# A change to a kernel

A Trainium2 kernel in raw Bass. Each change is traced through the code before it is run; then its result is given, and at the end why.

## The inputs

From the reference program:

~~~python
D_MODEL = 1024
BATCH = 1
SEQ = 256
DEPTH = 1
NSA_HEADS = 8
NSA_KV_GROUPS = 2
NSA_HEAD_DIM = 64
NSA_HEADS_PER_GROUP = NSA_HEADS // NSA_KV_GROUPS
NSA_WIDTH = NSA_HEADS * NSA_HEAD_DIM
NSA_KV_WIDTH = NSA_KV_GROUPS * NSA_HEAD_DIM
CMP_LEN = 32
CMP_STRIDE = 16
SLC_LEN = 64
SLC_TOPN = 16
WINDOW = 512
Q_BLOCK = 128
ROPE_THETA = 500000.0
ROPE_DIM = NSA_HEAD_DIM // 4
HG_HEADS = 4
HG_KEY_DIM = 128
HG_VAL_DIM = 128
HG_WIDTH = HG_HEADS * HG_VAL_DIM
HG_CHUNK = 64
N_GROUPS = 4
EXPERTS_PER_GROUP = 8
N_EXPERTS = N_GROUPS * EXPERTS_PER_GROUP
TOP_K_IN_GROUP = 2
D_FF_EXPERT = 512
RMS_EPS = 1e-6
NEG_INF = -1e30
FORCE_SCORE = 1e4
IN_SPLITS = [NSA_WIDTH, 6 * NSA_KV_WIDTH, 3 * NSA_HEADS,
             HG_HEADS * HG_KEY_DIM, HG_HEADS * HG_KEY_DIM, HG_WIDTH, HG_WIDTH, 2 * D_MODEL]
IN_COLS = sum(IN_SPLITS)
D_MIX = D_MODEL
D_ATTN = D_MIX // 2
D_SSM = D_MIX - D_ATTN
ATTN_HEADS = 4
ATTN_QK_DIM = D_ATTN // (2 * ATTN_HEADS)
ATTN_V_DIM = D_ATTN // ATTN_HEADS
def setup_inputs(seed=0):
    out = dict(first_inputs(seed))
    for name, value in second_inputs(seed + 1).items():
        if name != "x":
            out[name + "_2"] = value
    return out
def setup_inputs(seed=0):
    import zlib
    import numpy as np
    out = dict(_drawn_inputs(seed))
    spreads = {}
    factors = {'attn_norm': 4.212,
     'cmp_pos': 3.187,
     'hg_norm': 3.736,
     'b_grp': 8.0,
     'b_rtr': 7.124,
     'final_norm': 4.387,
     'b_ada_2': 3.291,
     'norm1_g_2': 8.0,
     'lq1_2': 6.937,
     'lk1_2': 5.326,
     'lk2_2': 5.032,
     'subln_g_2': 64.0,
     'ssm_a_re_2': 64.0,
     'ssm_a_im_2': 43.472,
     'ssm_log_dt_2': 47.2,
     'ssm_b_re_2': 58.976,
     'ssm_b_im_2': 64.0,
     'ssm_c_re_2': 54.888,
     'ssm_c_im_2': 53.912,
     'b_glu_2': 177.66,
     'norm2_g_2': 19.895,
     'b_router_2': 49.611,
     'b1_2': 33.774,
     'b2_2': 200.0,
     'final_g_2': 175.103,
     'ffn_norm': 2.928}
    for name, (base, spread) in spreads.items():
        noise = np.random.default_rng([zlib.crc32(name.encode()), seed]).standard_normal(out[name].shape)
        drawn = base * np.exp(spread * noise) if base else spread * noise
        out[name] = jnp.asarray(drawn.astype(out[name].dtype))
    for name, factor in factors.items():
        out[name] = (out[name] * factor).astype(out[name].dtype)
    return out
~~~

## The kernel

This version passes the check below. Parts that the changes do not touch are left out, as marked.

~~~python
import numpy as np
import concourse.bass as bass
from concourse import mybir
from contextlib import ExitStack
F32 = mybir.dt.float32
I32 = mybir.dt.int32
ALU = mybir.AluOpType
ACT = mybir.ActivationFunctionType
AX = mybir.AxisListType
T, D = 256, 1024
NT = T // 128
KC = D // 128
# ... lines 13 to 24 left out
WIDTHS = [("ident", 128), ("ones", 128), ("iota", 64), ("fours", 34), ("before", 128), ("causal", 128),
# ... lines 26 to 34 left out
def constants():
# ... lines 36 to 40 left out
    put("ident", np.eye(128))
# ... lines 42 to 70 left out
def bass_block_pair(nc, A, out):
    top = ExitStack()
    with top:
        def sbuf(ctx, name, shape, dt=F32):
            return ctx.enter_context(nc.sbuf_tensor(name, shape, dt))
# ... lines 76 to 78 left out
        def S(name):
            if name not in sems:
                sems[name] = cleared.pop() if cleared else top.enter_context(nc.semaphore(name))
            return sems[name]
# ... lines 83 to 92 left out
        X = sbuf(top, "X", [128, NT, D])
        hn = sbuf(top, "hn", [128, NT, KC, 128])
        hT = sbuf(top, "hT", [128, KC, T])
        grow = sbuf(top, "grow", [128, D])
        st = sbuf(top, "st", [128, 8])
        junk = sbuf(top, "junk", [128, D])
# ... lines 99 to 109 left out
        ps = top.enter_context(nc.psum_tensor("ps", [128, 8, 512], F32))
# ... lines 111 to 113 left out
        ident = K("ident")
# ... lines 115 to 235 left out
        class Norm:
            def __init__(self, tag, raw=False):
# ... lines 238 to 241 left out
                else:
                    self.sq = S(tag + "_squares")
                    self.hn = S(tag + "_normed")
                self.sd, self.rt = S(tag + "_variance"), S(tag + "_root")
                self.tr, self.ev = S(tag + "_transposed"), S(tag + "_hT")
            def act_root(self, a):
                a.wait_ge(self.sd, 1)
                nc.scalar.activation(st[:, 2:4], st[:, 2:4], ACT.Sqrt).then_inc(self.rt, 1)
            def act(self, a):
                self.act_root(a)
                self.act_copies(a)
            def act_copies(self, a):
                for t in range(KC):
                    if t % 2 == 0:
                        a.wait_ge(self.tr, t // 2 + 1)
                        nc.scalar.activation(hT[:, t:t + 2, :].rearrange("p t q -> p (t q)"), ps[:, t // 2, :],
                                             ACT.Copy).then_inc(self.ev, 1)
            def act_ready(self):
                nc.scalar.activation(st[:, 6:7], K("eps"), ACT.Sqrt)
            def part(self, ap, h):
                return ap.rearrange("q (p t) -> q p t", t=KC)[:, :, 4 * h:4 * h + 4]
            def act_square(self, a, i, h, scratch):
                a.wait_ge(self.sum, 2 * i + h + 1)
                a.wait_ge(self.sd, self.squares)
                nc.scalar.activation(scratch.rearrange("q (p t) -> q p t", t=4), self.part(X[:, i, :], h), ACT.Square,
                                     accum_out=st[:, i:i + 1]).then_inc(self.sd, 1)
                self.squares += 1
                if h == 0:
                    a.wait_ge(self.sd, self.squares)
                    nc.scalar.activation(st[:, 7:8], st[:, i:i + 1], ACT.Identity, scale=1.0 / D, bias=K("eps")).then_inc(self.sd, 1)
                    self.squares += 1
            def act_sqrt(self, a, i):
                a.wait_ge(self.sd, self.squares)
                nc.scalar.activation(st[:, 2 + i:3 + i], st[:, i:i + 1], ACT.Sqrt, scale=1.0 / D, bias=st[:, 7:8]).then_inc(self.rt, 1)
            def dve_root(self, v, i):
                v.wait_ge(self.rt, i + 1)
                nc.vector.reciprocal(st[:, 4 + i:5 + i], st[:, 2 + i:3 + i]).then_inc(self.iv, 1)
                v.wait_ge(self.iv, i + 1)
            def act_normed(self, a, i):
                a.wait_ge(self.iv, i + 1)
                nc.scalar.activation(hn[:, i].rearrange("q t p -> q p t"), X[:, i, :].rearrange("q (p t) -> q p t", t=KC), ACT.Copy,
                                     scale=st[:, 4 + i:5 + i])
            def act_turned(self, a, i, h, banks, xT):
                a.wait_ge(self.tr, 2 * i + h + 1)
                nc.scalar.activation(xT[:, 4 * h:4 * h + 4, i * 128:i * 128 + 128],
                                     ps[:, banks[i][h], :].rearrange("p (t q) -> p t q", t=4), ACT.Copy).then_inc(self.ev, 1)
            def pe_turn(self, pe, i, h, banks):
                pe.wait_ge(self.sum, 2 * i + h + 1)
                for t in range(4 * h, 4 * h + 4):
                    ins = nc.tensor.transpose(ps[:, banks[i][h], (t % 4) * 128:(t % 4) * 128 + 128],
                                              X[:, i, :].rearrange("q (p t) -> q t p", t=KC)[:, t, :], ident)
                ins.then_inc(self.tr, 1)
            def pe_logits(self, pe, i, h, q_lg, xT, wr, nr, logits):
                pe.wait_ge(self.ev, 2 * i + h + 1)
# ... lines 296 to 299 left out
        def choose(v, link, i, first, topk, logits, bias, q_lg, q_ex):
# ... lines 301 to 307 left out
            link(nv.scalar_tensor_tensor(out=lgE[:, i, 0:nr], in0=ps[:, logits[i], 0:nr], scalar=st[:, 4 + i:5 + i], in1=bias,
                                         op0=ALU.mult, op1=ALU.add))
            if first:
                lgG, lg = lgE[:, i, 0:4], lgE[:, i, 4:36]
                gm_, gq, gc = rs[:, 16 + i:17 + i], tied[:, i, 64:68], tied[:, i, 68:72]
                link(nv.tensor_reduce(gm_, lgG, AX.X, ALU.max))
# ... lines 314 to 328 left out
            link(nv.tensor_reduce(left, g, AX.X, ALU.add))
# ... lines 330 to 337 left out
        p1 = ExitStack()
        hgi, hgg, hqT, hfT = (aside1_sb[:, 0, 1024 * j:1024 * j + 1024].rearrange("p (i c) -> p i c", i=(2, 2, 4, 4)[j]) for j in range(4))
        qkv = aside1_sb[:, 1, 0:NT * C_HQ].rearrange("p (i c) -> p i c", i=NT)
        mrg = sbuf(p1, "mrg", [128, NT, 2 * D])
        lvl = sbuf(p1, "lvl", [128, LEVELS * 128])
        cv = sbuf(p1, "cv", [128, KC])
        cwide = sbuf(p1, "cwide", [128, KC, 32])
        hgn = sbuf(p1, "hgn", [128, 1])
        W1 = sbuf(p1, "W1", [128, 3584])
        p1end = ExitStack()
        W2 = p1end.enter_context(nc.sbuf_tensor("W2", [128, UNIT], F32, side="right"))
        Xf = X[:].rearrange("p i c -> p (i c)")
        mf = mrg[:].rearrange("p i c -> p (i c)")
        pos2, lbn = mf[0:32, 0:128], mf[0:8, 128:256]
        hnf = hn[:].rearrange("p i t q -> p (i t q)")
        hTf = hT[:].rearrange("p t q -> p (t q)")
# ... lines 354 to 356 left out
        kvc = grow[:, 0:512].rearrange("p (i g c) -> p i g c", i=2, g=2)
        PcT = grow[0:64, :].rearrange("p (i r q) -> p i r q", i=2, r=4)
# ... lines 359 to 372 left out
        onT = grow[:].rearrange("p (i r q) -> p i r q", i=2, r=4)
# ... lines 374 to 376 left out
        kk, bsum = W1[:, 0:1024], W1[:, 1024:2048]
        Am = [W1[:, 2048:2560], W1[:, 2560:3072], W1[:, 3072:3584]]
        hp_ = W2[:, 0:512]
        osq = hfT.rearrange("p (i a) t -> p i (a t)", i=2)
        hst = sm[:, 480:504]
        lb, oml = sm[:, 504:508], sm[:, 508:512]
        ohn = bsum.rearrange("p (i c) -> p i c", i=2)
# ... lines 384 to 389 stand in the diff
        xT1 = W1[:, 1536:3584].rearrange("p (t q) -> p t q", t=KC)
        q1_w = S("m1_router_weighed")
        q1_in, q1_lg, q1_ex = S("m1_router_in"), S("m1_logits"), S("m1_shifted")
        s_short, s_lvl = S("short_vectors_in"), S("level_masks_in")
        s_c, s_ca, s_cw = S("cond_in"), S("cond_activated"), S("cond_wide")
        s_cst, s_x, s_grow, s_wc = S("consts_in"), S("x_in"), S("gain_in"), S("cmp_weights_in")
        s_proj, s_pev, s_gate = S("proj_done"), S("proj_kept"), S("gates_ready")
        s_rope, s_tq, s_tqk, s_tv, s_tvk, s_sh, s_shk = (S(n) for n in (
# ... lines 398 to 413 left out
        def bc(ap, shape):
            return ap.to_broadcast(shape)
# ... lines 416 to 432 left out
        with nc.Block() as block:
            @block.sync
            def _(sp):
                sp.dma_start(X[:], A["x"][0].rearrange("(i q) d -> q i d", i=NT)).then_inc(s_x, 16)
# ... lines 437 to 454 left out
            def _(g):
# ... lines 456 to 459 left out
                g.wait_ge(s_cst, 16)
# ... lines 461 to 478 left out
            @block.vector
            def _(v):
                link = chain(v, "v_chain")
                nv = nc.vector
                nv.memset(st[:, 7:8], 1.0).then_inc(n0.sq, 1)
                v.wait_ge(s_x, 16)
                link(nv.tensor_tensor_reduce(out=junk[:], in0=X[:, 0, :], in1=X[:, 0, :], scale=1.0, scalar=0.0, op0=ALU.mult, op1=ALU.add,
# ... lines 486 to 498 stand in the diff
                    dv = Dl.rearrange("p (n k) -> p n k", k=2 * half)
                    ref = bc(bv[:, :, half - 1:half], [128, 512 // half, half])
                    nv.tensor_tensor(dv[:, :, half:], bv[:, :, half:], ref, ALU.subtract)
                    nv.tensor_tensor(dv[:, :, 0:half], ref, bv[:, :, 0:half], ALU.subtract).then_inc(h_d, 1)
                def Hpre():
                    v.wait_ge(s_lvl, 16)
                    v.wait_ge(s_shk, 1)
# ... lines 506 to 518 left out
                def H(n):
# ... lines 520 to 538 left out
                    m = ident if n == 0 else lvl[:, (n - 1) * 128:n * 128]
# ... lines 540 to 551 left out
                def Ho():
                    v.wait_ge(h_sq, 2)
                    link(nv.tensor_reduce(hst[:, 0:8], osq[:].rearrange("p i (h c) -> p (i h) c", h=4), AX.X, ALU.add))
# ... lines 555 to 583 left out
                def Nsc():
# ... lines 585 to 594 left out
                    link(nv.tensor_reduce(mx, S16, AX.X, ALU.max))
# ... lines 596 to 599 left out
                    link(nv.tensor_reduce(su, S16, AX.X, ALU.add))
# ... lines 601 to 610 left out
                def M(n):
# ... lines 612 to 624 left out
                    link(nv.tensor_reduce(m8, P8, AX.X, ALU.max))
# ... lines 626 to 631 left out
                def Bh(i):
                    v.wait_ge(b_h, i + 1)
                    v.wait_ge(s_gate, 2)
                    nv.tensor_tensor(mrg[:, i, D:], mrg[:, i, D:], ps[:, 6:8, :].rearrange("p b c -> p (b c)"), ALU.mult).then_inc(b_hm, 1)
                def Bn():
                    v.wait_ge(s_gate, 3)
                    v.wait_ge(b_hm, 2)
                    for i in range(NT):
                        v.wait_ge(b_m, i + 1)
                        link(nv.tensor_tensor(mrg[:, i, 0:D], mrg[:, i, 0:D], ps[:, 4 + 2 * i:6 + 2 * i, :].rearrange("p b c -> p (b c)"), ALU.mult))
                        nv.tensor_tensor(mrg[:, i, 0:D], mrg[:, i, 0:D], mrg[:, i, D:2 * D], ALU.add).then_inc(b_mx, 1)
                    v.wait_ge(s_x, 32)
                    def add_mixed(i, h):
                        v.wait_ge(b_o, 2 * i + h + 1)
                        x = n1.part(X[:, i, :], h)
# ... lines 647 to 649 left out
                    n1.dve_root(v, 0)
                    v.wait_ge(q1_in, 80)
                    choose(v, link, 0, True, 2, N1_LOGITS, bias1, q1_lg, q1_ex)
                    add_mixed(1, 0)
                    add_mixed(1, 1)
                    n1.dve_root(v, 1)
                    choose(v, link, 1, True, 2, N1_LOGITS, bias1, q1_lg, q1_ex)
                follow(dict(Hpre=Hpre, H=H, Ho=Ho, Hgate=Hgate, Nkv=Nkv, Ncmp=Ncmp, Nsc=Nsc, M=M, Bh=Bh, Bn=Bn))
# ... lines 658 to 664 stand in the diff
                na.activation(st[:, 6:7], st[:, 7:8], ACT.Sqrt)
                a.wait_ge(s_x, 16)
                na.activation(kk, X[:, 1, :], ACT.Square, accum_out=st[:, 1:2]).then_inc(n0.sq, 1)
# ... lines 668 to 674 stand in the diff
                    b, c = ada_at(f"A{j}")
                    na.activation(modrow[:, j, :], ps[:, b, c:c + 128], ACT.Copy).then_inc(s_pev, 1)
                    if FREES.get(f"A{j}"):
                        a.sem_inc(units_used, FREES[f"A{j}"])
                def F(n):
                    u, h = divmod(n, 2)
                    m = kept(f"F{n}")
                    a.wait_ge(s_proj, m)
# ... lines 683 to 688 left out
                    if type(dst) is tuple:
                        ins = na.activation(dst[0][:, h, dst[1]:dst[2]], src[:, 0:dst[2] - dst[1]], ACT.Copy)
                    else:
                        ins = na.activation(dst[:, 2 * h:2 * h + 2, :].rearrange("p a b -> p (a b)"), src, ACT.Sigmoid if u == 0 else ACT.Copy)
# ... lines 693 to 695 left out
                def Hpre():
                    a.wait_ge(s_sh, 1)
                    na.activation(sm[:, 384:424], ps[:, 4, 0:40], ACT.Copy).then_inc(s_shk, 1)
# ... lines 699 to 715 left out
                def Gate():
# ... lines 717 to 722 left out
                    a.dma_start(bias1[:, 0:4], A["b_grp"].to_broadcast([128, 4])).then_inc(q1_in, 16)
                    a.dma_start(bias1[:, 4:36], A["b_rtr"].to_broadcast([128, 32])).then_inc(q1_in, 16)
                def SigH():
                    a.wait_ge(s_pev, kept("F17"))
                    na.activation(mrg[:, :, D:], mrg[:, :, D:], ACT.Sigmoid).then_inc(s_gate, 1)
                def SigN():
                    a.wait_ge(s_pev, kept("F21"))
                    na.activation(mrg[:, :, 0:D], mrg[:, :, 0:D], ACT.Sigmoid).then_inc(s_gate, 1)
                def Nqk():
                    a.wait_ge(s_tq, 1)
                    for b in range(4):
                        dst = [qT[:, 0:2], qT[:, 2:4], kT[:, 0:2], kT[:, 2:4]][b]
                        na.activation(dst, ps[:, 2 + b, :].rearrange("p (a q) -> p a q", a=2), ACT.Copy).then_inc(s_tqk, 1)
                def Nkv():
                    a.wait_ge(s_tv, 1)
                    na.activation(kvT[:], ps[:, 2, :].rearrange("p (a q) -> p a q", a=2), ACT.Copy).then_inc(s_tvk, 1)
                def Nkc():
                    a.wait_ge(s_kct, 1)
                    na.activation(kcT, ps[:, 3, 0:64], ACT.Copy).then_inc(s_kctk, 1)
                def Nsc():
                    a.wait_ge(s_scs, 1)
                    S16 = Sc[:].rearrange("p i h n -> p (i h) n")[:, :, 0:NCMP]
                    na.activation(S16, S16, ACT.Exp, scale=0.125).then_inc(s_sce, 1)
                def Npc():
                    a.wait_ge(s_pct, 1)
                    for i in range(NT):
                        na.activation(PcT[:, i], ps[0:64, 2 + i, :].rearrange("p (r q) -> p r q", r=4), ACT.Copy).then_inc(s_pctk, 1)
                def Ht():
                    a.wait_ge(h_t, 1)
                    a.wait_ge(s_short, 64)
                    for b in range(2):
                        na.activation(ohT[:, 2 * b:2 * b + 2], ps[:, b, :].rearrange("p (a q) -> p a q", a=2), ACT.Copy,
                                      scale=hgn[:, 0:1]).then_inc(h_tk, 1)
                def M(n):
# ... lines 757 to 759 left out
                    for h in range(8):
                        row = P[:].rearrange("p s a k -> p (s a) k")[:, h, 0:nk]
                        ins = na.activation(row, row, ACT.Exp, bias=wts[:, 40 + h:41 + h], scale=0.125,
                                            accum_out=wts[:, 48 + h:49 + h])
                    ins.then_inc(s_exp, 1)
                def Qt(n):
# ... lines 766 to 770 left out
                    for kb in range(i + 1):
                        na.activation(PT[:, kb], ps[:, 2 + 2 * kb:4 + 2 * kb, :].rearrange("p b (c q) -> p (b c) q", c=4),
                                      ACT.Copy).then_inc(s_ptk, 1)
                def Qv(n):
                    i, ty = STEPS[n]
                    if ty:
                        a.wait_ge(s_pv, n + 1)
                        na.activation(onT[:, i].rearrange("p r q -> p (r q)"), ps[:, i, :], ACT.Copy).then_inc(s_o, 1)
                    if n == 3:
                        a.dma_start(X[:], A["x"][0].rearrange("(i q) d -> q i d", i=NT)).then_inc(s_x, 16)
                def Bt():
                    a.wait_ge(b_m, 2)
                    for t in range(4):
                        a.wait_ge(b_t, t + 1)
                        na.activation(hT[:, 2 * t:2 * t + 2, :].rearrange("p t q -> p (t q)"), ps[:, t, :],
                                      ACT.Copy).then_inc(b_tk, 1)
# ... lines 787 to 803 left out
            def _(pe):
# ... lines 805 to 815 left out
                    for t in range(KC):
                        for g in range(4):
                            ins = nt.matmul(ps[32 * g:32 * g + 32, b, c:c + 128], cwide[:, t, :], w[:, t, 128 * g:128 * g + 128],
                                            start=t == 0, stop=t == KC - 1, tile_position=(0, 32 * g), skip_group_check=True)
                    ins.then_inc(s_proj, 1)
                def norm():
                    pe.wait_ge(s_cst, 16)
# ... lines 823 to 829 stand in the diff
                    pe.wait_ge(s_short, 64)
                    nt.transpose(ps[:, 4, 0:32], pos2, K("ident", 32)[:, 0:32])
                    nt.transpose(ps[:, 4, 32:40], lbn, K("ident", 8)[:, 0:8]).then_inc(s_sh, 1)
                def F(n):
                    if n == 0:
                        norm()
                    u, h = divmod(n, 2)
# ... lines 837 to 841 left out
                    if m > 2:
                        pe.wait_ge(s_pev, m - 2)
                    if type(DEST[u]) is tuple:
                        for t in range(KC):
                            ins = nt.matmul(ps[:, 6 + m % 2, 0:width], hT[:, t, h * 128:h * 128 + 128],
                                            w[:, t, :], start=t == 0, stop=t == KC - 1)
                    else:
# ... lines 849 to 856 stand in the diff
                    if n == 0:
                        short()
                def H(n):
                    pe.wait_ge(h_f, 1)
                    pe.wait_ge(s_pev, kept("F3"))
                    if n:
                        pe.wait_ge(h_qk, n)
# ... lines 864 to 887 left out
                def Ht():
                    pe.wait_ge(h_g, 1)
                    for i in range(NT):
                        for h in range(4):
                            ins = nt.transpose(ps[:, h // 2, (h % 2) * 256 + i * 128:(h % 2) * 256 + i * 128 + 128],
                                               ohn[:, i, h * 128:h * 128 + 128], ident)
                    ins.then_inc(h_t, 1)
                def Nqk():
                    pe.wait_ge(s_rope, 1)
                    pe.wait_ge(s_shk, 1)
                    for i in range(NT):
                        for hp in range(4):
                            nt.transpose(ps[:, 2 + hp // 2, (hp % 2) * 256 + i * 128:(hp % 2) * 256 + i * 128 + 128],
                                         qkv[:, i, hp * 128:hp * 128 + 128], ident)
                        for x in range(4):
                            ins = nt.transpose(ps[:, 4 + x // 2, (x % 2) * 256 + i * 128:(x % 2) * 256 + i * 128 + 128],
                                               kdup[:, i, x].rearrange("p b c -> p (b c)"), ident)
                    ins.then_inc(s_tq, 1)
                def Nkv():
                    pe.wait_ge(s_tqk, 1)
                    for i in range(NT):
                        for g in range(2):
                            ins = nt.transpose(ps[:, 2, g * 256 + i * 128:g * 256 + i * 128 + 128], kvc[:, i, g, :], ident)
# ... lines 911 to 921 left out
                def Nkc():
                    pe.wait_ge(s_kcd, 1)
                    nt.transpose(ps[:, 3, 0:64], kcd, K("ident", 64)[:, 0:64]).then_inc(s_kct, 1)
# ... lines 925 to 933 left out
                def Npc():
                    pe.wait_ge(s_pc, 4)
                    for i in range(NT):
                        for r in range(4):
                            ins = nt.transpose(ps[0:64, 2 + i, r * 128:r * 128 + 128], Pc[:, i, r].rearrange("p g n -> p (g n)"), ident)
# ... lines 939 to 955 left out
                def Qt(n):
                    i, ty = STEPS[n]
                    pe.wait_ge(s_p, n + 1)
                    for kb in range(i + 1):
                        for h in range(8):
                            ins = nt.transpose(ps[:, 2 + 2 * kb + h // 4, (h % 4) * 128:(h % 4) * 128 + 128],
                                               P[:, h // 4, h % 4, kb * 128:kb * 128 + 128], ident)
# ... lines 963 to 1001 left out
                def Bt():
# ... lines 1003 to 1005 left out
                    for t in range(KC):
                        if t == 6:
                            pe.wait_ge(s_pev, kept("A11"))
                        for i in range(NT):
                            pe.wait_ge(b_mx, i + 1)
                            ins = nt.transpose(ps[:, t // 2, (t % 2) * 256 + i * 128:(t % 2) * 256 + i * 128 + 128],
                                               mrg[:, i, t * 128:t * 128 + 128], ident)
                        if t % 2:
                            ins.then_inc(b_t, 1)
                    def mix(i, h, k, chunks=range(4)):
                        unit_arrived(pe, K_OUT + k)
                        for c in chunks:
                            if i == 0 and h == 0:
                                pe.wait_ge(b_tk, 2 * k + c // 2 + 1)
                            ins = nt.matmul(ps[:, 4 + 2 * i + h, :], hT[:, 4 * k + c, i * 128:i * 128 + 128],
# ... lines 1021 to 1048 left out
        p1.close()
        def mixture(tag, base, w_src, w_dst, topk, first, logits, after, gain, aside, aside_in, beside={}):
# ... lines 1051 to 1069 left out
            hTf = hT[:].rearrange("p t q -> p (t q)")
# ... lines 1071 to 1080 left out
            def xg_act(t):
                src = ps[:, A0 + t // 4, (t % 4) * 128:(t % 4) * 128 + 128]
                scale = gcol[:, gain0 + t:gain0 + t + 1]
                if first:
                    return nc.scalar.activation(xgT[:, t, :], src, ACT.Copy, scale=scale)
                return nc.scalar.activation(xgT[:, t, :], src, ACT.Identity, scale=scale, bias=gcol[:, 2 * KC + t:2 * KC + t + 1])
# ... lines 1087 to 1107 left out
            def gates_dve(v, link):
# ... lines 1109 to 1111 left out
                link(nv.tensor_reduce(rs[:, 20:22], comb[:], AX.X, ALU.add))
                if first:
                    link(nv.tensor_reduce(rs[:, 22:24], ex[:, :, 32:36], AX.X, ALU.add))
# ... lines 1115 to 1119 left out
            def slots_dve(v, link):
                v.wait_ge(q_pos, 2)
                link(nc.vector.tensor_reduce(rs[:, 26:27], ps[:, SLOTS, 0:32], AX.X, ALU.max))
# ... lines 1123 to 1127 left out
            def bias_act(a):
                if not first:
                    a.wait_ge(q_bT, 1)
                    nc.scalar.activation(cT, ps[:, 7, 0:128], ACT.Copy).then_inc(q_bTk, 1)
# ... lines 1132 to 1138 left out
            def bias_pe(pe, u):
# ... lines 1140 to 1142 left out
                if u == 1:
                    pe.wait_ge(q_sel, 2)
                    for q in range(4):
                        ins = nt.matmul(ps[32 * q:32 * q + 32, 7, 0:128], comb[:, q // 2, :], ident, start=True, stop=True,
# ... lines 1147 to 1160 left out
            def bias_dve(v, link):
# ... lines 1162 to 1166 left out
                for i in range(NT):
                    ins = nc.vector.tensor_tensor(X[:, i, :], X[:, i, :], t[i], ALU.add)
# ... lines 1169 to 1184 left out
            def rounds(pre, used, ready_value, ready, used_base):
# ... lines 1186 to 1202 left out
                def gather(pe):
                    for t in range(KC):
                        for i in range(NT):
                            ins = nc.tensor.matmul(ps[:, A0 + t // 4, (t % 4) * 128:(t % 4) * 128 + 128], hn[:, i, t, :], Pm[:, i, :],
# ... lines 1207 to 1233 left out
                def pe_pair(pe, it, g, apart=False, prepare=None):
# ... lines 1235 to 1282 left out
                    for t in range(FT):
                        ins = nt.transpose(ps[:, C0 + t // 4, (t % 4) * 128:(t % 4) * 128 + 128], hid[:, t, :], ident)
# ... lines 1285 to 1287 left out
                    for i in range(NT):
                        if first:
                            for k in range(2):
                                for h in range(2):
                                    ins = nt.matmul(ps[64 * h:64 * h + 64, A0, 256 * k + 128 * i:256 * k + 128 * i + 128], Pg[:, i, 64 * k:64 * k + 64],
                                                    ident, start=True, stop=True, tile_position=(0, 64 * h), skip_group_check=True)
                        else:
                            ins = nt.transpose(ps[:, A0, i * 128:i * 128 + 128], Pg[:, i, :], ident)
# ... lines 1296 to 1345 left out
                def act_pair(a, it, g, prepare=None):
# ... lines 1347 to 1352 left out
                    else:
                        a.wait_ge(clip, it + 1)
                        na.activation(sg, gm, ACT.Silu, scale=1.702).then_inc(act1, 1)
# ... lines 1356 to 1359 left out
                    for b in range(FT // 4):
                        ins = na.activation(hidT[:, 4 * b:4 * b + 4, :].rearrange("p t c -> p (t c)"), ps[:, C0 + b, :], ACT.Copy,
                                            scale=1.0 if first else 1.0 / 1.702)
# ... lines 1363 to 1365 left out
                    if first:
                        a.wait_ge(used, up_used(it, per_group - 2))
                        na.activation(y[:, 0:512], ps[:, C0, :], ACT.Copy).then_inc(y_act, 1)
# ... lines 1369 to 1383 left out
                def dve_pair(v, link, it, g, p):
# ... lines 1385 to 1421 left out
                    if not first:
                        for h in range(2):
                            c = slice(512 * h, 512 * h + 512)
                            for i, (b, sm_) in enumerate(((A0, acc_a), (C0, acc_c))):
                                v.wait_ge(scat, it * 4 + (2 * h + i + 1))
                                ins = nv.tensor_tensor(X[:, i, c], X[:, i, c], ps[:, b + h, :], ALU.add)
# ... lines 1428 to 1430 left out
                    for i, (b, sm_) in enumerate(((A0, acc_a), (C0, acc_c))):
                        v.wait_ge(scat, it * 2 + (i + 1))
                        nv.tensor_tensor(X[:, i, :], X[:, i, :], ps[:, b:b + 2, :].rearrange("p b c -> p (b c)"), ALU.add).then_inc(sm_, 1)
# ... lines 1434 to 1559 left out
        mod = sbuf(p2, "mod", [128, 2 * D])
        shT = sbuf(p2, "shT", [128, KC])
        rowsin = mod[:, 0:2 * D].rearrange("p (j c) -> p j c", j=16)
# ... lines 1563 to 1568 left out
        shw = mod[:, D:2 * D].rearrange("p (t q) -> p t q", t=KC)
# ... lines 1570 to 1577 left out
        def z_loads(sp):
            sp.dma_start(wr2, A["w_router_2"][0].rearrange("(p t) n -> p t n", t=KC)).then_inc(q2_in, 16)
            sp.dma_start(bias2, A["b_router_2"].to_broadcast([128, 32])).then_inc(q2_in, 16)
# ... lines 1581 to 1591 left out
            for g in range(4):
                for o, n, ap in ((0, 12, A["b_ada_2"]), (12, 2, A["norm1_g_2"]), (14, 2, A["norm2_g_2"])):
                    sp.dma_start(rowsin[32 * g:32 * g + 32, o:o + n, :],
                                 ap.rearrange("a (j g c) -> a g j c", j=n, g=4)[:, g].to_broadcast([32, n, 128])).then_inc(f_in, 16)
        def z_pe(pe):
            pe.wait_ge(f_ld, 1)
            nc.tensor.transpose(ps[:, 2, 0:57], SV[:], K("ident", 57)[:, 0:57]).then_inc(z_vt, 1)
        def z_act(a):
            na = nc.scalar
            a.wait_ge(z_vt, 1)
            na.activation(VT[:], ps[:, 2, 0:57], ACT.Copy).then_inc(z_vtk, 1)
# ... lines 1603 to 1608 left out
            na.activation(cs_, t1_, ACT.Sin, scale=0.5).then_inc(z_ek, 1)
# ... lines 1610 to 1652 left out
        def z_tables(g):
# ... lines 1654 to 1682 left out
            for j8 in (slice(0, 8), slice(8, 16)):
# ... lines 1684 to 1690 left out
                while n < T:
                    a_r, a_i = Wp[:, 0, j8, 0:n], Wp[:, 1, j8, 0:n]
                    o_r, o_i = Wp[:, 0, j8, n:2 * n], Wp[:, 1, j8, n:2 * n]
                    u_ = [b[:, 0:8 * n].rearrange("p (j t) -> p j t", j=8) for b in (junk, grow)]
# ... lines 1695 to 1717 left out
        def spread_mod_act(a, rows_, n, done, kept_, banks):
            a.wait_ge(done, n + 1)
            for g in range(4):
                c = 0
                for dst in rows_:
                    w = dst.shape[-1] // 512
                    ins = nc.scalar.activation(dst.rearrange("p (j g c) -> p g j c", j=w, g=4)[:, g],
                                               ps[:, banks[g], c:c + 128 * w].rearrange("p (j c) -> p j c", j=w), ACT.Copy)
# ... lines 1726 to 1728 left out
        def prepare_pe(pe, u):
# ... lines 1730 to 1740 left out
            elif u == 2:
                pe.wait_ge(f_adak, 4)
                for t in range(KC):
                    ins = nt.matmul(ps[:, 2, t:t + 1], mod[0:1, 0:D].rearrange("q (p t) -> q t p", t=KC)[:, t, :], K("ones")[0:1, 0:1], start=True, stop=True)
# ... lines 1745 to 1752 left out
            else:
# ... lines 1754 to 1756 left out
                for q in range(4):
                    nt.transpose(ps[:, 2, q * 128:q * 128 + 128], Bp[:, k, 4 * q:4 * q + 4].rearrange("p j g c -> p (j g c)"), ident)
                    ins = nt.transpose(ps[:, 3, q * 128:q * 128 + 128], Cp[:, k, q, :], ident)
                ins.then_inc(f_ada, 1)
        def prepare_act(a, u):
# ... lines 1762 to 1772 left out
            if u == 2:
                a.wait_ge(f_ada, 3)
                na.activation(shT[:], ps[:, 2, 0:KC], ACT.Copy).then_inc(f_adak, 1)
            k = (u - 2) // 3
            if k:
                a.wait_ge(f_ada, 5)
                na.activation(bias2, ps[:, 3, 0:32], ACT.Copy).then_inc(f_adak, 1)
            a.wait_ge(f_ada, 4 + 2 * k)
            na.activation(CT[:, k].rearrange("p j c -> p (j c)"), ps[:, 3, :], ACT.Copy, scale=(1.0, -1.0)[k]).then_inc(f_adak, 1)
            na.activation(BT[:, k].rearrange("p j c -> p (j c)"), ps[:, 2, :], ACT.Copy).then_inc(f_adak, 1)
        def after1(sp):
            sp.wait_ge(z_bc, 1)
            sp.dma_start(grow[:], A["final_norm"].rearrange("(a d) -> a d", a=1).to_broadcast([128, D])).then_inc(s_grow, 16)
# ... lines 1786 to 1846 left out
        with nc.Block() as block:
            @block.sync
            def _(sp):
                for k in range(K_IN2 + 1, K_MOE2 + RING):
                    load_unit(sp, k)
                    if k == K_IN2 + 2:
                        for i, n in enumerate(("lq1_2", "lk1_2", "lq2_2", "lk2_2")):
                            sp.dma_start(lqk[:, i, :], A[n].to_broadcast([128, 64])).then_inc(f_lq, 16)
# ... lines 1855 to 1861 left out
            def _(pe):
                nt = nc.tensor
                for i in range(NT):
                    pe.wait_ge(nA.hn, i + 1)
                    for t in range(KC):
                        ins = nt.transpose(ps[:, t // 2, (t % 2) * 256 + i * 128:(t % 2) * 256 + i * 128 + 128], hn[:, i, t, :], ident)
                        if i and t % 2:
                            ins.then_inc(nA.tr, 1)
                def P(n):
# ... lines 1871 to 1880 left out
                    else:
                        for cb in range(2):
                            c = (2 * h + cb) * 128
                            for t in range(KC):
                                if n == 0 and cb == 0:
                                    pe.wait_ge(nA.ev if t < 4 else a_high, t % 4 + 1)
# ... lines 1887 to 2004 left out
                def Out():
# ... lines 2006 to 2027 left out
                    pe.wait_ge(n3.ev, 4)
# ... lines 2029 to 2031 left out
            def _(a):
# ... lines 2033 to 2035 left out
                na.activation(squared[0], X[:, 0, :], ACT.Square, accum_out=w2s[:, 4:5]).then_inc(a_sqx, 1)
                for i in range(NT):
                    a.wait_ge(a_scaled, i + 1)
                    na.activation(squared[1 - i], scaled[i], ACT.Square, accum_out=st[:, i:i + 1]).then_inc(nA.sd, 1)
                    a.wait_ge(nA.sd, i + 1)
                    a.wait_ge(a_small, 2)
                    na.activation(st[:, 2 + i:3 + i], st[:, i:i + 1], ACT.Sqrt, scale=1.0 / D, bias=w2s[:, i:i + 1]).then_inc(nA.rt, 1)
                na.activation(w2s[:, 2:4], w2s[:, 2:4], ACT.Sqrt).then_inc(a_final, 1)
                for t in range(4):
                    a.wait_ge(nA.tr, t // 2 + 1)
                    na.activation(hT[:, t, :], ps[:, t // 2, (t % 2) * 256:(t % 2) * 256 + 256], ACT.Identity, bias=shT[:, t:t + 1]).then_inc(nA.ev, 1)
                def P(n):
                    u, h = divmod(n, 2)
                    if n == 0:
                        a.wait_ge(p_a, 1)
                        na.activation(uT[:, 0], ps[:, 6, 0:256], ACT.Copy).then_inc(p_ak, 1)
                        a.wait_ge(s2_proj, 1)
                        na.activation(uT[:, 1], ps[:, 5, 0:256], ACT.Copy).then_inc(s2_pev, 1)
# ... lines 2054 to 2070 left out
                def Sc(i):
                    nk = 128 * (i + 1)
                    a.wait_ge(d_s, i + 1)
                    for m_ in range(2):
                        src = ps[:, 2 * m_:2 * m_ + 2, :].rearrange("p b (c k) -> p (b c) k", c=2)
                        na.activation(P2[i][:, 4 * m_:4 * m_ + 4, 0:nk], src[:, :, 0:nk], ACT.Copy).then_inc(d_sk, 1)
                def X_(i):
                    nk = 128 * (i + 1)
                    a.wait_ge(d_mx, i + 1)
                    for h in range(8):
                        ins = na.activation(P2[i][:, h, 0:nk], P2[i][:, h, 0:nk], ACT.Exp, bias=w2s[:, 24 * i + 8 + h:24 * i + 9 + h],
                                            scale=0.125, accum_out=w2s[:, 24 * i + 16 + h:24 * i + 17 + h])
                    ins.then_inc(d_exp, 1)
                def Tr(i):
# ... lines 2085 to 2087 left out
                    for kb in range(i + 1):
                        na.activation(PT2[:, kb], ps[:, 5 - kb, :].rearrange("p (c q) -> p c q", c=4), ACT.Copy).then_inc(d_tk, 1)
# ... lines 2090 to 2101 left out
                def Attn():
                    a.wait_ge(d_nt, 1)
                    for b in range(2):
                        na.activation(aT[:, 2 * b:2 * b + 2], ps[:, TURN[b], :].rearrange("p (a q) -> p a q", a=2), ACT.Copy,
                                      scale=lam[:, 5:6]).then_inc(d_ntk, 1)
# ... lines 2107 to 2133 left out
            def _(v):
                link = chain(v, "v_chain")
                nv = nc.vector
                v.wait_ge(s_grow, 32)
                nv.tensor_tensor(scaled[0], X[:, 0, :], grow[:], ALU.mult).then_inc(a_scaled, 1)
                link(nv.tensor_tensor_reduce(out=hn[:, 1].rearrange("q t p -> q (t p)"), in0=X[:, 1, :], in1=X[:, 1, :], scale=1.0, scalar=0.0,
                                             op0=ALU.mult, op1=ALU.add, accum_out=w2s[:, 5:6]))
                nv.tensor_tensor(scaled[1], X[:, 1, :], grow[:], ALU.mult).then_inc(a_scaled, 1)
                v.wait_ge(a_sqx, 1)
                nv.tensor_scalar(w2s[:, 0:2], w2s[:, 4:6], EPS / D, EPS * EPS, ALU.mult, ALU.add).then_inc(a_small, 1)
                nv.tensor_scalar(w2s[:, 2:4], w2s[:, 4:6], 1.0 / D, EPS, ALU.mult, ALU.add).then_inc(a_small, 1)
                v.wait_ge(a_scaled, 2)
                for i in range(NT):
                    v.wait_ge(nA.rt, i + 1)
                    link(nv.reciprocal(st[:, 4 + i:5 + i], st[:, 2 + i:3 + i]))
                    nv.scalar_tensor_tensor(out=hn[:, i].rearrange("q t p -> q p t"), in0=scaled[i].rearrange("q (p t) -> q p t", t=KC), scalar=st[:, 4 + i:5 + i],
                                            in1=junk[:].rearrange("q (p t) -> q p t", t=KC), op0=ALU.mult, op1=ALU.mult).then_inc(nA.hn, 1)
                for t in range(4, KC):
                    v.wait_ge(nA.tr, t // 2 + 1)
                    nv.tensor_scalar(hT[:, t, :], ps[:, t // 2, (t % 2) * 256:(t % 2) * 256 + 256], shT[:, t:t + 1], None, ALU.add).then_inc(a_high, 1)
# ... lines 2154 to 2158 left out
                def Dots():
                    v.wait_ge(f_lq, 64)
                    for i in range(2):
                        ins = nv.tensor_tensor_reduce(out=lqk[:, 2 * i, :], in0=lqk[:, 2 * i, :], in1=lqk[:, 2 * i + 1, :],
                                                      scale=1.0, scalar=0.0, op0=ALU.mult, op1=ALU.add, accum_out=lam[:, i:i + 1])
# ... lines 2164 to 2259 left out
        def last_gain(a):
            a.dma_start(grow[:], A["final_g_2"].rearrange("(a d) -> a d", a=1).to_broadcast([128, D])).then_inc(s_grow, 16)
# ... lines 2262 to 2264 left out
        def final_act(a):
# ... lines 2266 to 2268 left out
            na.activation(hnf[:, 0:D], X[:, 1, :], ACT.Square, accum_out=st[:, 1:2]).then_inc(nz.sq, 1)
            a.wait_ge(nz.sd, 1)
            na.activation(st[:, 2:3], st[:, 0:1], ACT.Sqrt, scale=1.0 / D, bias=K("eps")).then_inc(nz.rt, 1)
            a.wait_ge(nz.sq, 1)
            na.activation(st[:, 3:4], st[:, 1:2], ACT.Sqrt, scale=1.0 / D, bias=K("eps")).then_inc(nz.rt, 1)
            for h in range(2):
                a.wait_ge(z_x, 3 + h)
                a.dma_start(out[0, 128:256, HALF[h]], X[:, 1, HALF[h]]).then_inc(z_o, 16)
        def final_vector(v):
            link = chain(v, "v_chain")
            nv = nc.vector
            nv.memset(st[:, 7:8], 0.0).then_inc(z_all, 1)
            v.wait_ge(z_all, 1)
            nv.tensor_tensor_reduce(out=junk[:], in0=X[:, 0, :], in1=X[:, 0, :], scale=1.0, scalar=0.0, op0=ALU.mult, op1=ALU.add,
                                    accum_out=st[:, 0:1]).then_inc(nz.sd, 1)
            v.wait_ge(s_grow, 48)
# ... lines 2285 to 2291 left out
        def final_sync(sp):
            for h in range(2):
                sp.wait_ge(z_x, 1 + h)
                sp.dma_start(out[0, 0:128, HALF[h]], X[:, 0, HALF[h]]).then_inc(z_o, 16)
# ... lines 2296 to 2316 left out
~~~

## The check

Each version is built for the chip and then run in the instruction-level simulator with its race detector on. The run must end, and the outputs must be finite and agree with the reference within bounds. A version can fail by a data race, a semaphore race, a deadlock, NaN or inf, wrong values, a read of memory that it has not written, or a refusal by the build. The simulator fills memory that was never written with NaN and refuses most reads of bytes that still belong to an earlier tile. The race detector takes semaphore waits and drains, with what follows from them, as order. Queue order serves between TensorE's matmuls and transposes, except in the row-tile case below; on another engine it does not order a compute instruction's write after an earlier compute instruction's read, whatever the distance. It also counts as data races, when nothing orders them, two engines on one PSUM bank and 32-partition quadrant, reads included; two matmuls from different row tiles of one tiling mode into one bank and quadrant; and two Pool instructions in which different Q7 cores both read or both write the same 16 partitions, the cores being counted from each operand's start partition. A wait on an engine's compute instruction covers its earlier compute instructions. Most reads of SBUF or PSUM bytes last written under another tensor's name are refused, padding included.

## Change 1, to the kernel above

~~~diff
--- before.py
+++ after.py
@@ -384,6 +384,8 @@
         ohT = kk.rearrange("p (a q) -> p a q", a=4)
         aside1 = [S(f"m1_aside{j}_in") for j in range(ASIDE1)]
         n0 = Norm("n0")
+        n0_high = S("n0_hT_high")
+        n0col = sbuf(p1, "n0col", [128, KC])
         n1 = Norm("n1", True)
         N1_BANKS, N1_LOGITS = ((0, 1), (2, 3)), (4, 6)
         wr1, bias1 = router_tile(36), rbias[:, 0:36]
@@ -486,13 +488,15 @@
                                              accum_out=st[:, 0:1]))
                 v.wait_ge(n0.sq, 2)
                 nv.tensor_scalar(st[:, 2:4], st[:, 0:2], 1.0 / D, EPS, ALU.mult, ALU.add).then_inc(n0.sd, 1)
-                v.wait_ge(s_grow, 16)
+                v.wait_ge(s_cst, 16)
                 v.wait_ge(n0.rt, 1)
                 link(nv.reciprocal(st[:, 4:6], st[:, 2:4]))
                 for i in range(NT):
-                    nv.scalar_tensor_tensor(out=hn[:, i].rearrange("q t p -> q p t"), in0=X[:, i, :].rearrange("q (p t) -> q p t", t=KC),
-                                            scalar=st[:, 4 + i:5 + i], in1=grow[:].rearrange("q (p t) -> q p t", t=KC),
-                                            op0=ALU.mult, op1=ALU.mult).then_inc(n0.hn, 1)
+                    nv.tensor_scalar(hn[:, i, 0, :], ident, st[:, 4 + i:5 + i], None, ALU.mult).then_inc(n0.hn, 1)
+                v.wait_ge(s_grow, 16)
+                for t in (2, 3, 6, 7):
+                    v.wait_ge(n0.tr, t // 2 + 1)
+                    nv.tensor_scalar(hT[:, t, :], ps[:, t // 2, (t % 2) * 256:(t % 2) * 256 + 256], n0col[:, t:t + 1], None, ALU.mult).then_inc(n0_high, 1)
                 def exponents(L):
                     half = 1 << L
                     bv = bsum.rearrange("p (n k) -> p n k", k=2 * half)
@@ -658,7 +662,7 @@
             @block.scalar
             def _(a):
                 na = nc.scalar
-                a.dma_start(grow[:], A["attn_norm"].to_broadcast([128, D])).then_inc(s_grow, 16)
+                a.dma_start(n0col[:], A["attn_norm"][0].rearrange("(p t) -> p t", t=KC)).then_inc(s_grow, 16)
                 a.dma_start(cv[:], A["c_2"][0].rearrange("(p t) -> p t", t=KC)).then_inc(s_c, 16)
                 a.dma_start(CS[:], A["cst"][:, 0:CO["lvl"][0]]).then_inc(s_cst, 16)
                 a.wait_ge(n0.sq, 1)
@@ -668,7 +672,10 @@
                 n0.act_root(a)
                 a.wait_ge(s_c, 16)
                 na.activation(cv[:], cv[:], ACT.Silu).then_inc(s_ca, 1)
-                n0.act_copies(a)
+                a.wait_ge(s_grow, 16)
+                for t in (0, 1, 4, 5):
+                    a.wait_ge(n0.tr, t // 2 + 1)
+                    na.activation(hT[:, t, :], ps[:, t // 2, (t % 2) * 256:(t % 2) * 256 + 256], ACT.Copy, scale=n0col[:, t:t + 1]).then_inc(n0.ev, 1)
                 def Ada(j):
                     m = kept(f"A{j}")
                     a.wait_ge(s_proj, m)
@@ -823,7 +830,8 @@
                     for i in range(NT):
                         pe.wait_ge(n0.hn, i + 1)
                         for t in range(KC):
-                            ins = nt.transpose(ps[:, t // 2, (t % 2) * 256 + i * 128:(t % 2) * 256 + i * 128 + 128], hn[:, i, t, :], ident)
+                            ins = nt.matmul(ps[:, t // 2, (t % 2) * 256 + i * 128:(t % 2) * 256 + i * 128 + 128],
+                                            X[:, i, :].rearrange("q (p t) -> q t p", t=KC)[:, t, :], hn[:, i, 0, :], start=True, stop=True)
                             if i and t % 2:
                                 ins.then_inc(n0.tr, 1)
                 def short():
@@ -849,8 +857,8 @@
                         for cb in range(2):
                             c = (2 * h + cb) * 128
                             for t in range(KC):
-                                if n == 0 and cb == 0 and t % 2 == 0:
-                                    pe.wait_ge(n0.ev, t // 2 + 1)
+                                if n == 0 and cb == 0:
+                                    pe.wait_ge(n0_high if t // 2 % 2 else n0.ev, 2 * (t // 4) + t % 2 + 1)
                                 ins = nt.matmul(ps[:, 6 + m % 2, cb * 256:cb * 256 + 256], w[:, t, c:c + 128], hT[:, t, :],
                                                 start=t == 0, stop=t == KC - 1)
                     ins.then_inc(s_proj, 1)
~~~

### Trace

1. Hunks in order, no judgement:
- Setup: a new semaphore `n0_high`; a new tensor `n0col` [128, 8] F32 in `p1`, 32 bytes per partition.
- Vector: the first wait becomes `s_cst`; `hn[:, i, 0, :]` receives `ident` scaled by `st[:, 4+i]`; after a wait on `s_grow`, four writes go to `hT` tiles 2, 3, 6, 7 from PSUM banks 1 and 3, each incrementing `n0_high`.
- Scalar, first: the gain DMA targets `n0col` instead of `grow`, still 16 on `s_grow`.
- Scalar, second: `act_copies` gives way to four scaled copies into `hT` tiles 0, 1, 4, 5 from banks 0 and 2, on `n0.ev`.
- PE norm: a transpose of `hn` becomes a matmul with stationary `X` and moving `hn[:, i, 0, :]`.
- PE `F(0)`: one wait per t, on `n0_high` or `n0.ev`.

2. Does the matmul give the same numbers? `lhsT.T @ rhs` has lhsT[token, p] = X[token, 8p+t] and rhs = diag(1/rms). The output at [p, q] is X[q, 8p+t]/rms[q]. The old `hn[:, i, t, :]` held X[q, 8p+t]·gain/rms, and its transpose has the same layout. The missing gain is attn_norm[8p+t]. `A["attn_norm"][0].rearrange("(p t) -> p t", t=KC)` puts that at `n0col[p, t]`, and both evacuations use `n0col[:, t:t + 1]` on partition p. All eight tiles are scaled: 0, 1, 4, 5 on Scalar and 2, 3, 6, 7 on Vector. The algebra agrees; multiplication order changes only rounding.

3. Source slices of PSUM. PE writes bank t//2, columns (t%2)*256 + i*128. For t=0: bank 0 columns 0-255; t=3: bank 1 columns 256-511; t=7: bank 3 columns 256-511. The readers use `(t % 2) * 256:(t % 2) * 256 + 256` of `t // 2`. These match. Every matmul has `start=True, stop=True`, so none accumulates. Page "PSUM — Partial Sum Buffer" of the Trainium skill says `first_mm` clears bits and not data, so the neighbouring quarter of the bank survives.

4. Counts of `n0.tr`. It increments only for i=1 and odd t: values 1, 2, 3, 4 after t = 1, 3, 5, 7. By then i=0 has been issued completely, on the same queue. Scalar waits for t=0, 1: 1; t=4, 5: 3. Vector waits for t=2, 3: 2; t=6, 7: 4. Each is exactly the increment after the last write to the bank being read.

5. Could PE and a reader share a bank? After tr=1, PE goes on to banks 1, 2, 3, while Scalar reads bank 0. Vector reads bank 1 after tr=2, when PE is at bank 2. Scalar uses only banks 0 and 2, Vector only 1 and 3. No pair of engines meets during the norm. Later PE writes are `short()` into bank 4 and `F` into banks 6 and 7, then others after `F(0)`.

6. `F(0)` waits. t=0: `n0.ev` 1; t=1: `n0.ev` 2; t=2: t//2%2=1, `n0_high` 1; t=3: `n0_high` 2; t=4: `n0.ev` 3; t=5: `n0.ev` 4; t=6: `n0_high` 3; t=7: `n0_high` 4. Scalar's order 0, 1, 4, 5 gives ev 1..4 and Vector's 2, 3, 6, 7 gives high 1..4. Each wait names the increment of its own tile. After t=7, PE has passed all eight copies, so any later write to banks 0-3 follows both readers.

7. Could an `Ada` result put Scalar on bank 3 while Vector reads it? Those issued after `F(0)` are ordered by step 6 through `s_proj`. One issued before the norm could not live in banks 0-3, since the norm fills all 512 columns of each and Scalar's `Ada` copy comes after its norm copies. That closes it.

8. Inputs of the new reads. `ident`: Vector waits `s_cst` 16, raised by the DMA of `CS`, as PE and Pool also rely on. `st[:, 4:6]`: the reciprocal is inside `link`. `X` on PE: `n0.hn` >= 1 follows Vector's `v.wait_ge(s_x, 16)`, the full count of the only X load so far. `n0col`: both engines wait `s_grow` 16 before reading; the DMA writes all eight columns of 128 partitions under that name.

9. `s_grow` totals: still 16 from this load, so later waits of 32 and 48 keep their meaning. `grow` is no longer loaded here; its printed aliases `kvc`, `PcT`, `onT` are written by later stages, and `PcT` in full by `Npc`. The old vector reader of `grow` is gone with it.

10. Does moving the X read to PE expose a later write to X? The old last readers were on Vector; now PE reads until its norm ends. Scalar's `F` evacuations wait on `s_proj`, which PE raises after the norm. Vector's `Hpre` waits `s_shk`, which follows `s_sh` from `short()`, again after the norm on PE. The printed reload in `Qv(3)` is far later. Some aliases of `Xf` and the Pool code are left out; no printed writer precedes the PE read.

11. Does hn hold less than before? Only `hn[:, i, 0, :]` is written; tiles t=1..7 are not. The norm's matmul reads only t=0, all 128 columns. Aliases of `hnf` are left out, so whether some padding relied on the old values cannot be settled here.

12. Could the new Vector waits make a cycle? Vector waits for `n0.tr`; PE's norm needs `s_cst`, `n0.hn` 1 and 2, all raised earlier without waiting for Vector's copies. Scalar reaches its copies after `s_c` and the Silu. PE needs both copy sets only after the norm. The chain is Vector diag, PE norm, copies, `F(0)`: no cycle in the printed lines. The producer of `s_cw` is not printed.

13. Legality. A Vector `tensor_scalar` with a pointer scalar, `None` and one op, reading one PSUM operand and writing SBUF F32, is the form used for `nA`. `ACT.Copy` with a pointer scale occurs in `Ht`. The strided X operand has fp32 step 8 along the partition, with partitions in dim 0. The 128x128 fp32 output fits its bank. `n0col` adds 32 bytes at the end of the printed `p1` tensors; the space total and the semaphore total cannot be formed.

14. Weighing: no printed fault remains. The riskiest new access is PE's read of `X` in place of Vector's, closed for later writers by `ins.then_inc(s_proj, 1)` and `s_sh`, and for the source by `v.wait_ge(s_x, 16)` before `n0.hn`. Residual doubt lies in unprinted aliases of `X` and `hn`. The forecast is that the version passes.

Verdict before the run: it passes the check (chance of passing: 84 in 100).

### Result

The version passed the check.

## Why change 1 passed

A near version failed with a data race:

~~~text
PsumBankConflict: PSUM bank conflict (core 0): Activation READ(ps) and the earlier DVE READ(ps) both use PSUM bank 0, partitions 0-31, and nothing orders them: the earlier instruction is DVE instruction #8 and engine Activation is only synchronized with DVE instructions through #7.
[cut]
~~~

From that version to this one:

~~~diff
--- before.py
+++ after.py
@@ -385,5 +385,5 @@
         aside1 = [S(f"m1_aside{j}_in") for j in range(ASIDE1)]
         n0 = Norm("n0")
-        n0_odd = S("n0_hT_odd")
+        n0_high = S("n0_hT_high")
         n0col = sbuf(p1, "n0col", [128, KC])
         n1 = Norm("n1", True)
@@ -495,7 +495,7 @@
                     nv.tensor_scalar(hn[:, i, 0, :], ident, st[:, 4 + i:5 + i], None, ALU.mult).then_inc(n0.hn, 1)
                 v.wait_ge(s_grow, 16)
-                for t in range(1, KC, 2):
+                for t in (2, 3, 6, 7):
                     v.wait_ge(n0.tr, t // 2 + 1)
-                    nv.tensor_scalar(hT[:, t, :], ps[:, t // 2, 256:512], n0col[:, t:t + 1], None, ALU.mult).then_inc(n0_odd, 1)
+                    nv.tensor_scalar(hT[:, t, :], ps[:, t // 2, (t % 2) * 256:(t % 2) * 256 + 256], n0col[:, t:t + 1], None, ALU.mult).then_inc(n0_high, 1)
                 def exponents(L):
                     half = 1 << L
@@ -674,7 +674,7 @@
                 na.activation(cv[:], cv[:], ACT.Silu).then_inc(s_ca, 1)
                 a.wait_ge(s_grow, 16)
-                for t in range(0, KC, 2):
+                for t in (0, 1, 4, 5):
                     a.wait_ge(n0.tr, t // 2 + 1)
-                    na.activation(hT[:, t, :], ps[:, t // 2, 0:256], ACT.Copy, scale=n0col[:, t:t + 1]).then_inc(n0.ev, 1)
+                    na.activation(hT[:, t, :], ps[:, t // 2, (t % 2) * 256:(t % 2) * 256 + 256], ACT.Copy, scale=n0col[:, t:t + 1]).then_inc(n0.ev, 1)
                 def Ada(j):
                     m = kept(f"A{j}")
@@ -859,5 +859,5 @@
                             for t in range(KC):
                                 if n == 0 and cb == 0:
-                                    pe.wait_ge(n0_odd if t % 2 else n0.ev, t // 2 + 1)
+                                    pe.wait_ge(n0_high if t // 2 % 2 else n0.ev, 2 * (t // 4) + t % 2 + 1)
                                 ins = nt.matmul(ps[:, 6 + m % 2, cb * 256:cb * 256 + 256], w[:, t, c:c + 128], hT[:, t, :],
                                                 start=t == 0, stop=t == KC - 1)
~~~

The risky place is the split of the `hT` evacuation between Scalar and Vector, since both engines now read the transposed `X` out of `ps`. The passing version splits by bank: Scalar takes `for t in (0, 1, 4, 5)`, which with `t // 2` is banks 0 and 2; Vector takes `for t in (2, 3, 6, 7)`, banks 1 and 3. No bank is read by both engines, so no wait between them is needed.

The near version split by parity. Vector read `ps[:, t // 2, 256:512]` for t = 1, 3, 5, 7, and Scalar read `ps[:, t // 2, 0:256]` for t = 0, 2, 4, 6. Both engines therefore met in every bank 0 to 3, each ordered only after PE by `n0.tr`. The message names bank 0, an Activation read and a DVE read, with nothing ordering them; the likely pair is t = 0 against t = 1. Disjoint columns do not help: the PSUM page of the Trainium skill counts bank × quadrant, reads against reads included, and the message applies the same rule.

PE's side holds because `pe.wait_ge(n0_high if t // 2 % 2 else n0.ev, 2 * (t // 4) + t % 2 + 1)` gives 1, 2, 1, 2, 3, 4, 3, 4, matching the new order of increments.

The trace in hindsight. Step 5 decided it: "Scalar uses only banks 0 and 2, Vector only 1 and 3"; step 6 recounts correctly. Step 11 speaks of `hn`, and there "The norm's matmul reads only t=0" is true: the moving operand is `hn[:, i, 0, :]`, while the eight t-slices are read from `X`. Steps 7, 9, 10 and 11 rested partly on left-out lines: where `Ada` results lie, aliases of `Xf` and `hnf`, other uses of `grow`. The simulator pass settles those doubts for the checker, with the space and semaphore totals of step 13 and the unprinted producer of `s_cw` in step 12. Behaviour on a chip was not run.

To carry over. When a PSUM evacuation is divided between Scalar and Vector with no wait between them, list the banks each engine reads and divide by bank, not by columns within a bank, since reads of one bank and quadrant collide too.
